# A change to a kernel

A Trainium2 kernel in raw Bass. Each change is traced through the code before it is run; then its result is given, and at the end why.

## The inputs

From the reference program:

~~~python
D_MODEL = 1024
BATCH = 1
SEQ = 512
DEPTH = 2
CHUNK = 64
N_META = 16
D_FF = 2816
N_BRANCH = 3
BRANCH_W = 512
RW_HEADS = 8
RW_HEAD = 64
RW_LORA_W = 64
RW_LORA_A = 64
RW_LORA_G = 128
RW_COLS = 3 * BRANCH_W + RW_LORA_W + RW_LORA_A + RW_LORA_G
RW_GN_EPS = 64e-5
ML_HEADS = 4
ML_HEAD = 128
ML_CONV = 4
ML_CHUNK = 64
ML_COLS = 4 * BRANCH_W + 2 * ML_HEADS
DSA_HEADS = 8
DSA_HEAD = 64
DSA_LATENT = 128
IDX_HEADS = 8
IDX_HEAD = 64
TOPK_MAX = 256
QBLOCK = 128
DSA_COLS = BRANCH_W + DSA_LATENT + IDX_HEADS * IDX_HEAD + IDX_HEAD + IDX_HEADS
GATE_COLS = N_BRANCH * D_MODEL
N_IN = RW_COLS + ML_COLS + DSA_COLS + GATE_COLS
NORM_EPS = 1e-6
kernel_name = "hybrid_rwkv7_mlstm_dsa_macaron_encoder"
_drawn_inputs = setup_inputs
def setup_inputs(seed: int = 0) -> dict:
    key = jax.random.key(seed)
    ks = iter(jax.random.split(key, 32))
    f32 = jnp.float32
    def nrm(shape, scale):
        return jax.random.normal(next(ks), shape, f32) * scale
    return {
        "x": nrm((BATCH, SEQ, D_MODEL), 1.0),
        "meta_tokens": nrm((N_META, D_MODEL), 1.0),
        "norm_gain": 1.0 + nrm((DEPTH, 6, D_MODEL), 0.02),
        "ffn_w_in": nrm((DEPTH, 2, D_MODEL, 2 * D_FF), D_MODEL ** -0.5),
        "ffn_w_out": nrm((DEPTH, 2, D_FF, D_MODEL), D_FF ** -0.5),
        "w_in": nrm((DEPTH, D_MODEL, N_IN), D_MODEL ** -0.5),
        "rw_mu": jax.random.uniform(next(ks), (DEPTH, RW_COLS), f32),
        "rw_w0": jnp.linspace(-6.5, -1.5, BRANCH_W, dtype=f32) + nrm((DEPTH, BRANCH_W), 0.1),
        "rw_w_up": nrm((DEPTH, RW_LORA_W, BRANCH_W), RW_LORA_W ** -0.5),
        "rw_a0": nrm((DEPTH, BRANCH_W), 0.1),
        "rw_a_up": nrm((DEPTH, RW_LORA_A, BRANCH_W), RW_LORA_A ** -0.5),
        "rw_g_up": nrm((DEPTH, RW_LORA_G, BRANCH_W), RW_LORA_G ** -0.5),
        "rw_k_k": 0.85 + nrm((DEPTH, BRANCH_W), 0.02),
        "rw_k_a": 1.0 + nrm((DEPTH, BRANCH_W), 0.02),
        "rw_r_k": nrm((DEPTH, RW_HEADS, RW_HEAD), 0.1),
        "rw_gn_gain": 1.0 + nrm((DEPTH, BRANCH_W), 0.02),
        "rw_gn_bias": nrm((DEPTH, BRANCH_W), 0.02),
        "ml_conv_w": nrm((DEPTH, ML_CONV, 2 * BRANCH_W), ML_CONV ** -0.5),
        "ml_conv_b": nrm((DEPTH, 2 * BRANCH_W), 0.02),
        "ml_i_bias": nrm((DEPTH, ML_HEADS), 0.1),
        "ml_f_bias": jnp.linspace(3.0, 6.0, ML_HEADS, dtype=f32) + nrm((DEPTH, ML_HEADS), 0.1),
        "ml_norm_gain": 1.0 + nrm((DEPTH, BRANCH_W), 0.02),
        "dsa_kv_norm": 1.0 + nrm((DEPTH, DSA_LATENT), 0.02),
        "dsa_w_uk": nrm((DEPTH, DSA_HEADS, DSA_HEAD, DSA_LATENT), DSA_HEAD ** -0.5),
        "dsa_w_uv": nrm((DEPTH, DSA_HEADS, DSA_LATENT, DSA_HEAD), DSA_LATENT ** -0.5),
        "w_branch": nrm((DEPTH, N_BRANCH, BRANCH_W, D_MODEL), BRANCH_W ** -0.5),
        "w_out": nrm((DEPTH, D_MODEL, D_MODEL), D_MODEL ** -0.5),
    }
def setup_inputs(seed=0):
    import zlib
    import numpy as np
    out = dict(_drawn_inputs(seed))
    spreads = {}
    factors = {'rw_k_k': 3.073,
     'rw_gn_gain': 2.938,
     'ml_conv_b': 2.812,
     'ml_i_bias': 64.0,
     'ml_norm_gain': 2.836,
     'dsa_kv_norm': 3.766}
    for name, (base, spread) in spreads.items():
        noise = np.random.default_rng([zlib.crc32(name.encode()), seed]).standard_normal(out[name].shape)
        drawn = base * np.exp(spread * noise) if base else spread * noise
        out[name] = __import__('jax').numpy.asarray(drawn.astype(out[name].dtype))
    for name, factor in factors.items():
        out[name] = (out[name] * factor).astype(out[name].dtype)
    return out
~~~

## The kernel

This version passes the check below. Parts that the changes do not touch are left out, as marked.

~~~python
import math
from contextlib import ExitStack
import numpy as np
import concourse.bass as bass
from concourse import mybir
F32 = mybir.dt.float32
F32R = mybir.dt.float32r
ALU = mybir.AluOpType
ACT = mybir.ActivationFunctionType
AX = mybir.AxisListType.X
ds = bass.ds
P = 128
D_MODEL, SEQ, N_META, DEPTH, D_FF = 1024, 512, 16, 2, 2816
T = SEQ + N_META
H2 = T // 2
KD = D_MODEL // P
# ... lines 17 to 32 left out
G_NORM, G_CONVW, G_CONVB, G_MU, G_W0, G_A0, G_KK, G_KA, G_RK, G_GG, G_GB, G_MLN, G_KVN = (
    0, 48, 80, 88, 102, 106, 110, 114, 118, 122, 126, 130, 134)
G_END = 135
# ... lines 36 to 42 left out
ST_ = [(s, min(P, T - s)) for s in range(0, T, P)]
class Cut:
    def __init__(self, t0):
        self.t0 = t0
# ... lines 47 to 51 left out
WHOLE, TOKENS = Cut(0), Cut(N_META)
# ... lines 53 to 66 left out
def build_program(nc, x, meta_tokens, norm_gain, ffn_w_in, ffn_w_out, w_in, rw_mu, rw_w0, rw_w_up,
# ... lines 68 to 71 left out
    with ctx:
# ... lines 73 to 77 left out
        def S(name):
            if name not in named:
                if len(named) == len(signals):
                    signals.append(sem(f"signal{len(signals)}"))
                named[name] = signals[len(named)]
            return named[name]
        def sb(stack, name, shape, dt=F32, side="left"):
            names[name] = names.get(name, 0) + 1
            return stack.enter_context(nc.sbuf_tensor(f"{name}_{names[name]}", shape, dt, side=side))
        PS = ctx.enter_context(nc.psum_tensor("PS", [P, 8, 512], F32))
# ... lines 88 to 92 left out
        ident = sb(ctx, "ident", [P, P])
# ... lines 94 to 98 left out
        prm = sb(ctx, "prm", [P, G_END])
# ... lines 100 to 153 left out
        class Params:
# ... lines 155 to 183 left out
            def out(self, v, bank):
                v.wait_ge(S("params_turned"), 1)
                nc.vector.tensor_copy(prm[:], bank[:, 0:G_END]).then_inc(S("params"), 1)
        def phase_start(st):
            xt = sb(st, "xt", [P, 5, D_MODEL])
            firstp = Params(st)
            with nc.Block() as block:
# ... lines 191 to 197 left out
                def _(g):
# ... lines 199 to 202 left out
                    g.sem_inc(S("ident"), 1)
# ... lines 204 to 231 left out
                def _(pe):
                    pe.wait_ge(S("ident"), 1)
# ... lines 234 to 259 left out
        class Lead:
            def __init__(self, st, ring, pre, banks, later):
                self.ring, self.pre, self.later = ring, pre, later
                self.rq = sb(st, "rq", [P, 2, 8])
# ... lines 264 to 267 left out
            def gain(self, k):
                return prm[:, self.pre + k:self.pre + k + 1]
            def root(self, act, x):
                act.wait_ge(S("recip"), x + 1)
                nc.scalar.activation(self.rq[:, x], self.rq[:, x], ACT.Sqrt).then_inc(S("rsqrt"), 1)
            def scalar(self, act, between=None):
                nc.scalar.activation(self.rq[:, 0], ones[:, 0:8], ACT.Sqrt).then_inc(S("table"), 1)
# ... lines 275 to 279 left out
                for k in range(KD):
                    act.wait_ge(S("h_new"), k + 1)
                    if self.later:
                        nc.scalar.activation(uh[:, k], h[:, k], ACT.Copy, scale=self.gain(k)).then_inc(S("u_high"), 1)
                    if k >= 2:
                        act.wait_ge(S("h_summed"), k - 1)
                    nc.scalar.activation(self.ring[k % 2], h[:, k], ACT.Square).then_inc(S("squares"), 1)
# ... lines 287 to 291 left out
                else:
                    self.root(act, 1)
                    for k in range(KD):
                        act.wait_ge(S("normed"), k + 1)
                        nc.scalar.activation(uh[:, k], self.ring[k % 4], ACT.Copy).then_inc(S("u_high"), 1)
# ... lines 297 to 305 left out
            def occupy(self, pe, count):
                for _ in range(count):
                    nc.tensor.matmul(self.idle, ones[:], ones[:], start=True, stop=True)
# ... lines 309 to 313 left out
            def tensor_square(self, pe, k):
                pe.wait_ge(S("squares"), k + 1)
                if not self.later:
                    token_square_sums(self.bank, self.ring[k % 2], k == 0, k == KD - 1).then_inc(S("h_summed"), 1)
# ... lines 318 to 323 left out
            def factor(self, v, own, x):
                full = len(ST_) - 1
                m = ST_[full][1]
                rq = self.rq[:, x]
# ... lines 328 to 331 left out
                nc.vector.reciprocal(rq, rq).then_inc(S("recip"), 1)
            def vector(self, v):
# ... lines 334 to 354 left out
                if self.later:
                    own(nc.vector.tensor_scalar(halves(rs[:]), self.wide_sums, 1.0 / D_MODEL, EPS, ALU.mult, ALU.add))
                    v.sem_inc(S("sums_read"), 1)
# ... lines 358 to 361 left out
                def subtract(k):
                    v.wait_ge(S("u_high"), k + 1)
                    nc.vector.tensor_tensor(ul[:, k], self.ring[k % 4], uh[:, k].bitcast(F32), ALU.subtract
                                            ).then_inc(S("u_low"), 1)
                for k in range(KD):
                    if k >= 4:
                        v.wait_ge(S("u_low"), k - 3)
                    nc.vector.scalar_tensor_tensor(out=self.ring[k % 4], in0=h[:, k], scalar=self.gain(k),
# ... lines 370 to 386 left out
        class Out:
            def __init__(self, st, gain, scale, done, cut):
                self.gs = sb(st, "gs", [P, KD])
                self.gain, self.scale, self.done, self.cut = gain, scale, done, cut
            def gains(self, v):
                nc.vector.tensor_scalar(self.gs[:], prm[:, self.gain:self.gain + KD], self.scale, None, ALU.mult
# ... lines 393 to 414 left out
        def phase_ffn(hh, hl, l, which, pre, gain, cut):
            with ExitStack() as st:
# ... lines 417 to 427 left out
                out = Out(st, gain, 0.5, S("unit_done"), cut)
                lead = Lead(st, [hid[:, 0], hid[:, 1]], pre, (6, 4, 0), True)
                nextp = Params(st) if which and l + 1 < DEPTH else None
                with nc.Block() as block:
                    @block.sync
                    def _(sp):
# ... lines 434 to 438 left out
                        for n, (t, k0) in enumerate(first):
# ... lines 440 to 463 left out
                    def _(pe):
# ... lines 465 to 496 left out
                        pe.wait_ge(S("sums_read"), 1)
# ... lines 498 to 521 left out
                        if not nextp:
                            lead.occupy(pe, 5)
# ... lines 524 to 586 left out
                            v.wait_ge(S("gs"), 1)
                            nextp.out(v, PS[:, 0])
            clear()
# ... lines 590 to 596 stand in the diff
            yl = sb(st, "y_low", [P, 4, T], F32R)
            part = sb(st, "part", [P, 2, T])
            high_of = (y0[0], yh, y0[0])
            low_of = (y0[1], yl, y0[1])
            wv = w_in[ds(l, 1)].rearrange("a (k p) n -> p (a k) n", p=P)
# ... lines 602 to 607 stand in the diff
                    if made(s, m) >= 0:
                        units += [("g", s, m, 0), ("g", s, m, 4)]
                    units += [("b", s, m, 0)]
            units += [("o", 0, m, k0) for m in range(KD) for k0 in (0, 4)]
            NU = len(units)
            at_unit = {u: i for i, u in enumerate(units)}
# ... lines 614 to 617 left out
            out = Out(st, gain, 1.0, done, cut)
            with nc.Block() as block:
                @block.sync
                def _(sp):
                    for u, (kind, s, m, k0) in enumerate(units):
# ... lines 623 to 637 left out
                def _(act):
# ... lines 639 to 642 left out
                    def y_high(s, k):
                        if s == 2:
                            act.wait_ge(done, at_unit["b", 0, KD - 1, 0] + 1)
                        nc.scalar.activation(high_of[s][:, k, cut.t0:T], y_of[s][:, k, cut.t0:T], ACT.Copy
                                             ).then_inc(S("y_high"), 1)
                    def gate(s, m):
# ... lines 649 to 651 left out
                        nc.scalar.activation(cut.of(vg[:, n % 4]), gate_ps(n), ACT.Sigmoid).then_inc(act_evac, 1)
                    for u in range(NU + R):
                        if R <= u < NU:
                            high(u)
                        if u < KD:
                            nc.scalar.activation(gates[:, u, cut.t0:T], gates[:, u, cut.t0:T], ACT.Sigmoid).then_inc(S("first_gate"), 1)
                        elif u < KD + EARLY:
                            x = vg[:, u - KD, cut.t0:T]
                            nc.scalar.activation(x, x, ACT.Sigmoid).then_inc(S("first_gate"), 1)
                        if u < R:
                            continue
                        kind, s, m, k0 = units[u - R]
# ... lines 664 to 674 stand in the diff
                        n, q = made(s, m), s * KD + m
                        if kind == "g":
                            if k0 == 0 and n >= 2:
# ... lines 678 to 683 left out
                        else:
# ... lines 685 to 691 left out
                            dst, x, high_, low_, nk = PS[:, 2 * (m % 4):2 * (m % 4) + cut.a, 0:cut.n], k0, mh, ml, KD
# ... lines 693 to 706 left out
                def _(v):
                    own = Chain(v, dve_own)
                    tt = nc.vector.tensor_tensor
                    def y_low(s, k):
# ... lines 711 to 716 stand in the diff
                        v.wait_ge(S("first_gate"), m + 1)
                        tt(cut.of(gates[:, m]), branch_ps(m), cut.of(gates[:, m]), ALU.mult).then_inc(S("multiplied"), 1)
                        if 1 <= m < 5:
                            y_low(1, m - 1)
                    for s in (1, 2):
                        for m in range(KD):
                            n, q = made(s, m), s * KD + m
                            x = gates[:, m, cut.t0:T]
# ... lines 725 to 729 left out
                            factor = vg[:, m % 4]
                            tt(cut.of(part[:, q % 2]), branch_ps(q), cut.of(factor), ALU.mult
                               ).then_inc(S("multiplied"), 1)
                            v.wait_ge(S("multiplied"), q + 1)
                            own(tt(x, x, part[:, q % 2, cut.t0:T], ALU.add))
                            if s == 1 and 1 <= m < 5:
                                y_low(2, m - 1)
                            if s == 2:
                                own(nc.vector.tensor_copy(mh[:, m, cut.t0:T], x))
                                tt(ml[:, m, cut.t0:T], x, mh[:, m, cut.t0:T].bitcast(F32), ALU.subtract).then_inc(S("mixture"), 1)
                    out.add(v)
        def phase_end(st):
            ot = sb(st, "ot", [P, 4, D_MODEL])
            with nc.Block() as block:
                @block.tensor
                def _(pe):
                    for j in range(4):
                        for q in range(2):
# ... lines 748 to 750 left out
                            for f in range(4):
                                last = nc.tensor.transpose(PS[:, n % 4, f * P:(f + 1) * P],
                                                           h[:, 4 * q + f, N_META + j * P:N_META + (j + 1) * P],
                                                           ident[:])
# ... lines 755 to 767 left out
        def phase_rwkv(pj, pj_dsa, tok, y_of, l, st):
            s1, s2, s3, s4 = (sb(st, f"rw_s{i}", [P, 4, T]) for i in range(4))
            gup = sb(st, "gup", [P, BW])
            rq = sb(st, "rw_rq", [P, 8 * len(ST_)])
# ... lines 772 to 775 left out
            wide = sb(early, "wide", [P, 4, len(ST_), P])
            def widen(wide, name):
                for m in range(4):
                    nc.vector.tensor_copy(
                        wide[:, m].rearrange("p j (b n) -> p j b n", b=2),
                        rq[:].rearrange("p (j c) -> p j c", c=8)[:, :, 2 * m:2 * m + 2].unsqueeze(3)
                        .broadcast_to([P, len(ST_), 2, 64])).then_inc(S(name), 1)
            per_parity = half_ones[:].rearrange("p (a b) -> p a b", b=64)[:, :, 0]
            r_, k_, v_ = pj[:, T_R:T_R + 4], pj[:, T_K:T_K + 4], pj[:, T_V:T_V + 4]
            yb, a_, kh = y_of
            fl = lambda t: t.rearrange("p a n -> p (a n)")
            col = lambda c, m: prm[:, c + m:c + m + 1]
# ... lines 788 to 796 left out
            lead = Lead(early, [s4[:, 0], s4[:, 1]], G_NORM + 2 * KD, (0, 2, 6), True)
# ... lines 798 to 806 left out
            with nc.Block() as block:
# ... lines 808 to 824 left out
                def _(v):
                    own = Chain(v, dve_own)
                    nc.vector.tensor_scalar(omm[:], prm[:, G_MU:G_MU + 14], -1.0, 1.0, ALU.mult, ALU.add
                                            ).then_inc(S("omm"), 1)
                    own(nc.vector.tensor_scalar(omka[:], prm[:, G_KA:G_KA + 4], -1.0, 1.0, ALU.mult, ALU.add))
                    lead.vector(v)
                    own(nc.vector.memset(rq[:], 1.0))
# ... lines 832 to 844 left out
                    def mix(i):
# ... lines 846 to 848 left out
                        own(nc.vector.scalar_tensor_tensor(
                            out=pj[:, t, 1:T], in0=raw[:, i % RAW, 0:T - 1], scalar=col(G_MU, t), in1=pj[:, t, 1:T],
# ... lines 851 to 866 left out
                    own(token_sums_out(rq, 2, 1e-24, 0.0, ALU.max, ALU.add))
                    nc.vector.reciprocal(rq[:], rq[:]).then_inc(S("kappa_recip"), 1)
# ... lines 869 to 890 left out
                    ends = full(s2)[:, :, :, CH - 1:CH].broadcast_to([P, 4, NFULL, CH])
                    last_end = s2[:, :, T - 1:T].broadcast_to([P, 4, T - NFULL * CH])
# ... lines 893 to 903 left out
                def _(act):
                    def sigmoid(i):
# ... lines 906 to 908 left out
                        nc.scalar.activation(halves(dst), slot(i), ACT.Sigmoid, bias=col(c, m)
# ... lines 910 to 912 left out
                    def copied(i):
                        t = ORDER[i]
                        act.wait_ge(S("d_out"), i + 1)
                        nc.scalar.activation(pj[:, t], raw[:, i % RAW], ACT.Copy, scale=omm[:, t:t + 1]
                                             ).then_inc(S("copied"), 1)
                    def after(given):
                        if given % KD == 0 and given <= KD * nrw:
                            copied(given // KD - 1)
                        dense.after(act, given, False)
                    def first_high(act, k):
                        if k in (None, 0, 1):
                            dense.after(act, 0, False, {None: 2, 0: 3, 1: 4}[k])
                        if k in (5, 6, 7):
                            dense.after(act, 4 * (k - 4), False)
# ... lines 927 to 929 left out
                    after(16)
                    act.wait_ge(S("mixed"), 1)
                    nc.scalar.activation(th[64:P], pj[64:P, T_WA], ACT.Copy)
                    nc.scalar.activation(th[0:64], pj[0:64, T_WA], ACT.Tanh).then_inc(S("th"), 1)
                    for given in range(20, 44, 4):
                        after(given)
                    after(44)
                    sigmoid(0)
                    sigmoid(1)
                    after(48)
                    sigmoid(2)
                    sigmoid(3)
                    after(52)
                    sigmoid(4)
                    sigmoid(5)
                    after(56)
                    sigmoid(6)
                    sigmoid(7)
                    after(60)
                    act.wait_ge(S("mixed"), 6)
                    nc.scalar.activation(pj[:, T_G], pj[:, T_G], ACT.Sigmoid)
                    after(64)
                    act.wait_ge(S("kappa"), 4)
                    nc.scalar.activation(s4[:], kh, ACT.Square).then_inc(S("kappa_squares"), 1)
                    after(68)
                    after(72)
# ... lines 956 to 964 left out
                    nc.scalar.activation(rq[:], rq[:], ACT.Sqrt).then_inc(S("kappa_rsqrt"), 1)
# ... lines 966 to 970 left out
                def _(pe):
# ... lines 972 to 992 left out
                    pe.wait_ge(S("sums_read"), 1)
# ... lines 994 to 1038 left out
            with nc.Block() as block:
# ... lines 1040 to 1045 left out
                def _(v):
                    tt = nc.vector.tensor_tensor
                    nc.vector.memset(state[:, 0], 0.0).then_inc(S("state"), 1)
                    for g in range(NG + 1):
                        p = g - 1
                        if g < NG:
# ... lines 1052 to 1055 left out
                            tt(below[:], near_ps[:, :, 1],
                               masks[:, 2].unsqueeze(1).broadcast_to([P, 4, 64]), ALU.mult).then_inc(S("below"), 1)
                            v.wait_ge(S("near"), g + 1)
                            tt(za[:], near[:, :, 0], eye2[:].unsqueeze(1).broadcast_to([P, 4, 64]), ALU.add).then_inc(S("first_factor"), 1)
# ... lines 1060 to 1074 left out
                        if g and LEN[p] == CH:
                            v.wait_ge(S("doubled"), g)
                            v.wait_ge(S("x0"), g)
                            tt(x1[:], xps, x0[:], ALU.add).then_inc(S("x1"), 1)
                        if g < NG:
                            v.wait_ge(S("fourth_made"), 2 * g + 2)
                            v.wait_ge(S("first_factor"), g + 1)
                            tt(zb[:], zps, za[:], ALU.add).then_inc(S("second_factor"), 1)
                        if g and LEN[p] == CH:
                            v.wait_ge(S("solved"), g)
                            v.wait_ge(S("x1"), g)
                            tt(x2[:], xps, x1[:], ALU.add).then_inc(S("x2"), 1)
                        if g < NG:
                            v.wait_ge(S("eighth_made"), g + 1)
                            v.wait_ge(S("second_factor"), g + 1)
                            tt(za[:], zps, zb[:], ALU.add).then_inc(S("third_factor"), 1)
                        if g and g < NG:
                            v.wait_ge(S("state_made"), g)
                            v.wait_ge(S("faded"), g)
                            tt(state[:, g % 2], sps, faded[:], ALU.add).then_inc(S("state"), 1)
                        if g < NG:
                            v.wait_ge(S("inverse_made"), g + 1)
                            v.wait_ge(S("third_factor"), g + 1)
                            tt(inv[:], zps, za[:], ALU.add).then_inc(S("inverse"), 1)
# ... lines 1099 to 1341 left out
            with nc.Block() as block:
# ... lines 1343 to 1346 left out
                def _(v):
# ... lines 1348 to 1365 left out
                    def gated(m):
                        v.wait_ge(S("joined"), m + 1)
                        v.wait_ge(S("gates"), m + 1)
# ... lines 1369 to 1380 left out
                    nc.vector.reciprocal(rq[:], rq[:]).then_inc(S("var_recip"), 1)
# ... lines 1382 to 1393 left out
                def _(act):
# ... lines 1395 to 1398 left out
                    nc.scalar.activation(rq[:], rq[:], ACT.Sqrt).then_inc(S("var_rsqrt"), 1)
                @block.tensor
                def _(pe):
# ... lines 1402 to 1424 left out
                    def gates(m):
# ... lines 1426 to 1448 left out
        class Dense:
# ... lines 1450 to 1546 left out
            def after(self, act, given, whole=True, upto=None):
# ... lines 1548 to 1556 left out
        def phase_dsa(pj, tok, of_ml, y_of, l, st):
# ... lines 1558 to 1593 left out
            with nc.Block() as block:
# ... lines 1595 to 1604 left out
                def _(pe):
                    def index(j, hd):
# ... lines 1607 to 1612 left out
                        for k0, k1 in spans(t0 + n):
                            last = nc.tensor.matmul(flat(2 * q)[0:n, k0:k1], pj[QI + hd // 2][b:b + 64, t0:t0 + n],
                                                    pj[KI][b:b + 64, k0:k1], start=True, stop=True)
                        last.then_inc(S("index"), 1)
                    def logits(j, hd):
# ... lines 1618 to 1623 left out
                        for k0, k1 in spans(t0 + n):
                            last = nc.tensor.matmul(flat(2 * q)[0:n, k0:k1], qlat[:, hd, t0:t0 + n],
                                                    pj[CKV][:, k0:k1], start=True, stop=True)
                        last.then_inc(S("logits"), 1)
                    def turn(j, hd):
# ... lines 1629 to 1633 left out
                        for m in list(range(1, j + 1)) + [0]:
# ... lines 1635 to 1638 left out
                            last = nc.tensor.transpose(dst, lg[0:n, e % 3, k0:k0 + kn], ident[0:n, 0:n])
# ... lines 1640 to 1660 left out
                    for hd in range(H):
# ... lines 1662 to 1664 left out
                        for a in range(2):
                            last = nc.tensor.matmul(PS[:, 2 * m + a, 0:H2], wuk[b:b + 64, hd // 2],
                                                    pj[Q0 + hd // 2][b:b + 64, a * H2:(a + 1) * H2],
# ... lines 1668 to 1672 left out
                    for j, (t0, n) in enumerate(QT):
                        nc.tensor.matmul(PS[0:n, j], pj[CKV][:, t0:t0 + n], wuv[:].rearrange("p a d -> p (a d)"),
# ... lines 1675 to 1679 left out
                    for j, (t0, n) in enumerate(QT):
# ... lines 1681 to 1700 left out
                def _(act):
# ... lines 1702 to 1735 left out
                    def values_out(j, a):
                        t0, n = QT[j]
                        act.wait_ge(S("value_made"), j * H // 2 + a + 1)
                        nc.scalar.activation(y_of[2][:, a, t0:t0 + n], PS[:, 5, 0:n], ACT.Copy).then_inc(S("y"), 1)
# ... lines 1740 to 1742 left out
                    for hd in range(H):
# ... lines 1744 to 1747 left out
                        if hd == 3:
                            dense.after(act, 0)
                    dense.after(act, START[0])
                    for j, (t0, n) in enumerate(QT):
                        if j + 1 < NQ:
                            if j == 0:
                                relus(0, 0)
                                relus(0, 1)
                                dense.after(act, START[0] + START[1])
# ... lines 1757 to 1760 left out
                            else:
                                dense.after(act, sum(START))
# ... lines 1763 to 1767 left out
                        for hd in range(H):
# ... lines 1769 to 1775 left out
                            dense.after(act, given_after[j * H + hd])
# ... lines 1777 to 1780 left out
                def _(v):
# ... lines 1782 to 1805 left out
                    nc.vector.scalar_tensor_tensor(out=ckv, in0=ckv, scalar=prm[:, G_KVN:G_KVN + 1], in1=rs[:],
                                                   op0=ALU.mult, op1=ALU.mult).then_inc(S("ckv"), 1)
                    dense.lows(v, dense.RING)
                    for j, (t0, n) in enumerate(QT):
                        own(nc.vector.tensor_scalar(wi[0:n, j], tok[0:n, j, 0:H], 512.0 ** -0.5, None, ALU.mult))
                    own(nc.vector.memset(bias[:, 0, 0:N_META], 0.0))
                    for j, (t0, n) in enumerate(QT):
# ... lines 1813 to 1815 left out
                    for j, (t0, n) in enumerate(QT):
# ... lines 1817 to 1851 left out
                        if more:
                            nk1 = sum(QT[j + 1])
                            b1 = bias[:, (j + 1) % 2]
# ... lines 1855 to 1861 stand in the diff
            cv0 = sb(st, "cv0", [P, T])
            vt = sb(st, "vt", [P, NS, BW])
            weights = sb(st, "weights", [P, T])
# ... lines 1865 to 1868 left out
            one4 = ones[0:4, 0:1].broadcast_to([4, T])
# ... lines 1870 to 1872 left out
            ss = sb(st, "ss", [P, 2, T])
            tmp4, bsum, msum = nmb[0:4, H - 1], ss[0:4, 1], ss[0:4, 0]
            den, floor = (sb(st, n, [P, 4 * len(ST_)]) for n in ("den", "floor"))
# ... lines 1876 to 1882 stand in the diff
                cut.of(gates[:, EARLY + t] if t < KD - EARLY else vg[:, t - (KD - EARLY)]), ps, ACT.Copy)
            dense = Dense(st, w_in[ds(l, 1)].rearrange("a (k p) n -> p (a k) n", p=P),
                          [((0, C_GATE + P * (EARLY + t), P),) for t in range(KD)], put, (6, 2, 6, 2, 6, 6, 6, 6), ring=ring, ahead=branch_blocks(l)[0:4], cut=cut)
# ... lines 1886 to 1893 left out
            OUT_FIRST, OUT_REST = PS[:, 3, 0:P], (PS[:, 4], PS[:, 5])
            SCORE_BANK = (0, 2, 0, 1, 2)
            sums = lambda hd: OUT_REST[hd % 2][:, 0:4 * NS]
# ... lines 1897 to 1903 stand in the diff
            def score_out(i, j0, j1):
                return (flat(0)[:, SHIFT + j0:SHIFT + j1] if i == 0 else
                        PS[:, SCORE_BANK[i], j0 - P:j1 - P])
            def value_out(hd, j0, j1):
                return OUT_FIRST[:, j0:j1] if j1 <= P else OUT_REST[hd % 2][:, j0 - P + 112:j1 - P + 112]
            with nc.Block() as block:
                @block.sync
                def _(sp):
                    for c, src in enumerate((ml_i_bias, ml_f_bias)):
# ... lines 1913 to 1916 left out
                def _(pe):
                    def scores(e):
                        hd, i = steps[e]
                        s0, n = ST_[i]
# ... lines 1921 to 1928 left out
                    def values(e):
                        hd, i = steps[e]
                        s0, n = ST_[i]
# ... lines 1932 to 1934 left out
                        if i == 0 and hd >= 2:
                            pe.wait_ge(S("sums_read"), hd - 1)
# ... lines 1937 to 1941 left out
                    def column_sums(dst, src, hd, name):
                        for j, (t0, n) in enumerate(ST_):
# ... lines 1944 to 1952 left out
                    def occupy(count):
                        for _ in range(count):
                            nc.tensor.matmul(PS[:, 6, 0:P], ones[:], ones[:], start=True, stop=True,
                                             skip_group_check=True)
                    def spread_factor(hd):
                        pe.wait_ge(S("factor"), hd + 1)
                        for j, (t0, n) in enumerate(ST_):
                            last = nc.tensor.matmul(flat(H_SPREAD[hd])[:, t0:t0 + n],
                                                    rq[0:n, 4 * j + hd:4 * j + hd + 1].broadcast_to([n, P]),
                                                    ident[0:n, 0:n], start=True, stop=True)
                        last.then_inc(S("h_spread"), 1)
                    for g in range(2):
                        for j, (t0, n) in enumerate(QT):
                            b, c = (1, 0) if j == 4 else (0, t0)
                            last = nc.tensor.transpose(PS[0:4, 2 * g + b, c:c + n], tok[0:n, j, 8 + 4 * g:12 + 4 * g],
                                                       ident[0:n, 0:n])
                    last.then_inc(S("gates_turned"), 1)
                    for j, (t0, n) in enumerate(ST_):
                        if j >= 4:
                            pe.wait_ge(S("v_out"), j - 3)
                        for m in range(4):
                            last = nc.tensor.transpose(PS[0:n, 4 + j % 4, m * P:(m + 1) * P],
                                                       vg[:, m, t0:t0 + n], ident[:])
                        last.then_inc(S("v_turned"), 1)
                    pe.wait_ge(S("v_out"), 4)
                    occupy(10)
# ... lines 1979 to 1982 left out
                    for j, (t0, n) in enumerate(ST_):
                        last = nc.tensor.transpose(PS[0:n, 0, 4 * j:4 * j + 4], tmp4[:, t0:t0 + n], ident[0:4, 0:4])
# ... lines 1985 to 2004 left out
                    for j, (t0, n) in enumerate(ST_):
                        last = nc.tensor.transpose(PS[0:n, 3, 4 * j:4 * j + 4], bsum[:, t0:t0 + n], ident[0:4, 0:4])
# ... lines 2007 to 2009 left out
                    for e, (hd, i) in enumerate(steps):
# ... lines 2011 to 2020 left out
                    spread_factor(0)
                    dense.blocks(pe, TAIL // 2)
                    square_sums(H - 1)
                    spread_factor(1)
# ... lines 2025 to 2033 stand in the diff
                    own(g.memset(triangle[:], 0.0))
                    g.affine_select(out=triangle[:], in_=triangle[:], compare_op=ALU.is_ge, fill=NEG, base=0,
                                    pattern=[[1, P]], channel_multiplier=-1).then_inc(S("triangle"), 1)
                    for u in range(dense.units):
                        dense.low(g, u)
                    for u in range(dense.units, dense.all_units - 1):
# ... lines 2040 to 2045 stand in the diff
                @block.vector
                def _(v):
                    own = Chain(v, dve_own)
                    tt = nc.vector.tensor_tensor
                    def convolve(m):
                        w, dst = tile(m), convolved(m)
                        own(nc.vector.tensor_scalar(
                            dst, pj[:, m], prm[:, G_CONVW + 24 + w:G_CONVW + 25 + w],
                            prm[:, G_CONVB + w:G_CONVB + w + 1], ALU.mult, ALU.add))
                        for back in (1, 2, 3):
                            c = G_CONVW + 8 * (3 - back) + w
                            own(nc.vector.scalar_tensor_tensor(
                                out=dst[:, back:T], in0=pj[:, m, 0:T - back], scalar=prm[:, c:c + 1],
# ... lines 2059 to 2083 left out
                    for j, (t0, n) in enumerate(ST_):
# ... lines 2085 to 2087 left out
                    for t in (den, floor, rq):
# ... lines 2089 to 2091 left out
                    def decay(e):
                        hd, i = steps[e]
                        s0, n = ST_[i]
# ... lines 2095 to 2110 left out
                    def read_sums(hd):
# ... lines 2112 to 2114 left out
                        both(rq, hsums(hd), hd)
                        v.sem_inc(S("sums_read"), 1)
                    def normalizer(first, last):
                        d, f, r = (t[:].rearrange("p (j h) -> p j h", h=H)[:, :, first:last] for t in (den, floor, rq))
                        own(tt(f, f, d, ALU.max))
                        own(nc.vector.tensor_scalar(d, d, -1.0, None, ALU.mult))
                        own(tt(d, f, d, ALU.max))
                        own(nc.vector.reciprocal(d, d))
                        own(nc.vector.tensor_scalar(r, r, 1.0 / P, None, ALU.mult))
                        own(tt(r, r, d, ALU.mult))
                        own(tt(r, r, d, ALU.mult))
                        own(nc.vector.tensor_scalar(r, r, EPS, None, ALU.add))
                        own(nc.vector.reciprocal(r, r))
                        v.sem_inc(S("h_recip"), 1)
                    def factor(hd):
                        r = rq[:, hd::4]
                        tt(r, r, den[:, hd::4], ALU.mult).then_inc(S("factor"), 1)
                    def normalized(hd):
# ... lines 2133 to 2139 stand in the diff
                    v.wait_ge(S("triangle"), 1)
                    decay(0)
                    decay(1)
# ... lines 2143 to 2146 left out
                    for e, (hd, i) in enumerate(steps):
                        if e + 2 < len(steps):
                            decay(e + 2)
                        s0, n = ST_[i]
# ... lines 2151 to 2157 left out
                        if i:
# ... lines 2159 to 2161 left out
                            tt(total, total, ss[0:n, e % 2, s0:T], ALU.add
# ... lines 2163 to 2170 left out
                    normalized(0)
                    read_sums(H - 1)
                    normalizer(H - 1, H)
# ... lines 2174 to 2181 stand in the diff
                    def v_out(j):
                        n = ST_[j][1]
                        act.wait_ge(S("v_turned"), j + 1)
# ... lines 2185 to 2190 left out
                    dense.after(act, 0, upto=1)
                    act.wait_ge(S("gates_in"), 1)
                    own(nc.scalar.activation(msum[:], gf[:], ACT.Abs))
                    own(nc.scalar.activation(msum[:], msum[:], ACT.Exp, scale=-1.0))
                    own(nc.scalar.activation(msum[:], msum[:], ACT.Ln, bias=1.0))
# ... lines 2196 to 2202 stand in the diff
                    nc.scalar.activation(bsum, bsum, ACT.Exp).then_inc(S("floor_exp"), 1)
                    dense.after(act, 16)
# ... lines 2205 to 2207 left out
                    for m in range(8):
                        if m < 6:
                            dense.after(act, 20 + 4 * m)
                        silu(m)
                    def first_out(hd):
                        act.wait_ge(S("summed"), NS * hd + 1)
                        nc.scalar.activation(hy[:, hd, 0:P], OUT_FIRST, ACT.Copy).then_inc(S("first_out"), 1)
                    def sums_out(hd):
                        act.wait_ge(S("summed"), NS * (hd + 1))
                        nc.scalar.activation(hy[:, hd, P:T], value_out(hd, P, T), ACT.Copy).then_inc(S("sums_out"), 1)
                        act.wait_ge(S("first_out"), hd + 1)
                        act.wait_ge(S("sums_out"), hd + 1)
                        nc.scalar.activation(hq(hd), hy[:, hd], ACT.Square).then_inc(S("h_squares"), 1)
                    def root(first, last, count):
                        act.wait_ge(S("h_recip"), count)
                        r = rq[:].rearrange("p (j h) -> p j h", h=H)[:, :, first:last]
                        nc.scalar.activation(r, r, ACT.Sqrt).then_inc(S("h_rsqrt"), 1)
                    for e, (hd, i) in enumerate(steps):
                        s0, n = ST_[i]
# ... lines 2227 to 2239 left out
                        if e:
                            dense.after(act, given[e - 1], upto=dense.units)
# ... lines 2242 to 2244 left out
                    dense.after(act, given[-1])
                    for k in range(4):
                        nc.scalar.activation(y0[0][:, k, cut.t0:T], y_of[0][:, k, cut.t0:T], ACT.Copy
                                             ).then_inc(S("y_high"), 1)
                    dense.after(act, KD * dense.tiles)
# ... lines 2250 to 2255 left out
        for l in range(DEPTH):
            after = WHOLE if l + 1 < DEPTH else TOKENS
            def ffn(which, gain, cut):
                with ExitStack() as st:
                    hh = sb(st, "hidden_high", [P, KF, T], F32R)
                    hl = sb(st, "hidden_low", [P, KF, T], F32R)
                    phase_ffn(hh, hl, l, which, G_NORM + KD * 4 * which, gain, cut)
            ffn(0, G_NORM + KD, WHOLE)
            with ExitStack() as outer:
                y_dsa = sb(outer, "y_dsa", [P, 4, T])
                y_of = (fo[:, 0:4], fo[:, 4:8], y_dsa[:])
                tok = sb(outer, "tok", [P, 5, 16], side="right")
                gates = sb(outer, "gates", [P, KD, T])
                with ExitStack() as late:
                    with ExitStack() as front:
                        kv = sb(front, "kv_dsa", [P, 2, T])
                        pj_dsa = ([gates[:, t] for t in range(4)] + [kv[:, 0]] + [gates[:, 4 + t] for t in range(4)] +
                                  [kv[:, 1]])
                        with ExitStack() as st:
                            pj = sb(st, "pj_rw", [P, 14, T])
# ... lines 2276 to 2293 stand in the diff
                    debug(nc, "y_dsa", y_dsa, l)
# ... lines 2295 to 2301 stand in the diff
        run(phase_end)
_INS = ["x", "meta_tokens", "norm_gain", "ffn_w_in", "ffn_w_out", "w_in", "rw_mu", "rw_w0", "rw_w_up", "rw_a0",
        "rw_a_up", "rw_g_up", "rw_k_k", "rw_k_a", "rw_r_k", "rw_gn_gain", "rw_gn_bias", "ml_conv_w", "ml_conv_b",
# ... lines 2305 to 2318 left out
~~~

## The check

Each version is built for the chip and then run in the instruction-level simulator with its race detector on. The run must end, and the outputs must be finite and agree with the reference within bounds. A version can fail by a data race, a semaphore race, a deadlock, NaN or inf, wrong values, a read of memory that it has not written, or a refusal by the build. The simulator fills memory that was never written with NaN and refuses most reads of bytes that still belong to an earlier tile. The race detector takes semaphore waits and drains, with what follows from them, as order. Queue order serves between TensorE's matmuls and transposes, except in the row-tile case below; on another engine it does not order a compute instruction's write after an earlier compute instruction's read, whatever the distance. It also counts as data races, when nothing orders them, two engines on one PSUM bank and 32-partition quadrant, reads included; two matmuls from different row tiles of one tiling mode into one bank and quadrant; and two Pool instructions in which different Q7 cores both read or both write the same 16 partitions, the cores being counted from each operand's start partition. A wait on an engine's compute instruction covers its earlier compute instructions. Most reads of SBUF or PSUM bytes last written under another tensor's name are refused, padding included.

## Change 1, to the kernel above

~~~diff
--- before.py
+++ after.py
@@ -590,7 +590,7 @@
         def branch_blocks(l):
             wb = w_branch[ds(l, 1)].rearrange("a g (k p) n -> p (a g k) n", p=P)
             return [wb[:, 0:4, m * P:(m + 1) * P] for m in range(KD)]
-        def phase_merge(gates, vg, y0, y_of, mh, ml, ring, l, gain, cut, st):
+        def phase_merge(gates, vg, y0, y_of, mh, ml, rq, o_gate, ring, l, gain, cut, st):
             R = 4
             W, WH, WL = ring
             yh = sb(st, "y_high", [P, 4, T], F32R)
@@ -602,6 +602,8 @@
             wo = w_out[ds(l, 1)].rearrange("a (k p) n -> p (a k) n", p=P)
             wb = w_branch[ds(l, 1)].rearrange("a g (k p) n -> p (a g k) n", p=P)
             made = lambda s, m: (s - 1) * KD + m - EARLY
+            hy = y_of[1]
+            factor_of = lambda hd: PS[:, 2 * (hd - 2):2 * (hd - 2) + 2].rearrange("p a n -> p (a n)")[:, 0:T]
             units = [("b", 0, m, 0) for m in range(KD)]
             for s in (1, 2):
                 for m in range(KD):
@@ -664,11 +666,17 @@
                         if kind == "g" and k0:
                             gate(s, m)
                         if kind == "b" and s < 2 and m < 4:
+                            if s == 0 and m >= 2:
+                                act.wait_ge(S("last_heads"), m - 1)
                             y_high(s + 1, m)
                         if kind == "o" and k0:
                             out.put(act, m, u - R + 1)
                 @block.tensor
                 def _(pe):
+                    for j, (t0, n) in enumerate(ST_):
+                        last = nc.tensor.matmul(factor_of(3)[:, t0:t0 + n], rq[0:n, 4 * j + 3:4 * j + 4].broadcast_to([n, P]),
+                                                ident[0:n, 0:n], start=True, stop=True)
+                    last.then_inc(S("last_spread"), 1)
                     for u, (kind, s, m, k0) in enumerate(units):
                         if u >= R:
                             pe.wait_ge(S("split"), u - R + 1)
@@ -711,6 +719,13 @@
                         v.wait_ge(S("y_high"), 4 * (s - 1) + k + 1)
                         tt(low_of[s][:, k, cut.t0:T], y_of[s][:, k, cut.t0:T], high_of[s][:, k, cut.t0:T].bitcast(F32),
                            ALU.subtract).then_inc(S("y_low"), 1)
+                    for hd in (2, 3):
+                        if hd == 3:
+                            v.wait_ge(S("last_spread"), 1)
+                        own(tt(hy[:, hd], hy[:, hd], factor_of(hd), ALU.mult))
+                        nc.vector.scalar_tensor_tensor(
+                            out=hy[:, hd], in0=hy[:, hd], scalar=prm[:, G_MLN + hd:G_MLN + hd + 1], in1=o_gate[:, hd - 2],
+                            op0=ALU.mult, op1=ALU.mult).then_inc(S("last_heads"), 1)
                     out.gains(v)
                     for m in range(KD):
                         v.wait_ge(done, at_unit["b", 0, m, 0] + 1)
@@ -1855,7 +1870,7 @@
                             own(nc.vector.tensor_scalar(b1[:, 0:nk1], score[:, 0:nk1], TAKEN, NEG,
                                                         ALU.not_equal, ALU.mult))
                             own(nc.vector.memset(b1[0:64, nk1 - 64:nk1], NEG))
-        def phase_mlstm(pj, vg, tok, gates, y_of, y0, ring, l, cut, st):
+        def phase_mlstm(pj, o_gate, vg, tok, gates, y_of, y0, rq, ring, l, cut, st):
             H = 4
             MO = 8
             NS = len(ST_)
@@ -1876,7 +1891,6 @@
             tile = lambda m: m // 2 + 4 * (m % 2)
             convolved = lambda m: pj[:, m - 1] if m else cv0[:]
             hq = lambda hd: convolved(2 * hd)
-            rq = sb(st, "ml_rq", [P, 4 * len(ST_)])
             flat = lambda b: PS[:, b:b + 2].rearrange("p a n -> p (a n)")
             hy = y_of[1]
             put = lambda act, t, ps: nc.scalar.activation(
@@ -1897,7 +1911,7 @@
             hsums = lambda hd: OUT_REST[hd % 2][:, 32:32 + 4 * NS]
             pair = lambda b: PS[:, b:b + 2, 0:H2]
             SPREAD = (4, 0, 4, 0)
-            H_SPREAD = (0, 2, 0, 4)
+            H_SPREAD = (0, 2, 0)
             rest = ST_[-1][1]
             def spans(j0):
                 return ((0, P), (P, T)) if j0 == 0 else ((j0, T),)
@@ -2025,9 +2039,7 @@
                     pe.wait_ge(S("h_normed"), 1)
                     spread_factor(2)
                     pe.wait_ge(S("d_out"), dense.tiles)
-                    occupy(6)
-                    pe.wait_ge(S("sums_read"), H)
-                    spread_factor(3)
+                    occupy(8)
                 @block.gpsimd
                 def _(g):
                     own = Chain(g, pool_own)
@@ -2040,6 +2052,8 @@
                         dense.low(g, u)
                     for k in range(4):
                         g.wait_ge(S("y_high"), k + 1)
+                        if k == 1:
+                            g.wait_ge(S("h_recip"), 2)
                         g.tensor_tensor(y0[1][:, k, cut.t0:T], y_of[0][:, k, cut.t0:T],
                                         y0[0][:, k, cut.t0:T].bitcast(F32), ALU.subtract)
                     dense.low(g, dense.all_units - 1)
@@ -2133,7 +2147,8 @@
                         v.wait_ge(S("h_spread"), hd + 1)
                         own(tt(hy[:, hd], hy[:, hd], flat(H_SPREAD[hd])[:, 0:T], ALU.mult))
                         v.sem_inc(S("h_normed"), 1)
-                        v.wait_ge(S("o_gate"), 1)
+                        if hd == 0:
+                            v.wait_ge(S("o_gate"), 1)
                         nc.vector.scalar_tensor_tensor(
                             out=hy[:, hd], in0=hy[:, hd], scalar=prm[:, G_MLN + hd:G_MLN + hd + 1], in1=pj[:, MO + hd],
                             op0=ALU.mult, op1=ALU.mult)
@@ -2174,8 +2189,6 @@
                     normalized(1)
                     v.wait_ge(S("h_rsqrt"), 2)
                     factor(H - 1)
-                    normalized(2)
-                    normalized(3)
                 @block.scalar
                 def _(act):
                     own = Chain(act, act_own)
@@ -2196,7 +2209,8 @@
                     act.sem_inc(S("softplus"), 1)
                     dense.after(act, 0)
                     dense.after(act, 4)
-                    nc.scalar.activation(pj[:, MO:MO + 4], pj[:, MO:MO + 4], ACT.Sigmoid).then_inc(S("o_gate"), 1)
+                    nc.scalar.activation(pj[:, MO:MO + 2], pj[:, MO:MO + 2], ACT.Sigmoid).then_inc(S("o_gate"), 1)
+                    nc.scalar.activation(o_gate[:], o_gate[:], ACT.Sigmoid)
                     dense.after(act, 8)
                     dense.after(act, 12)
                     act.wait_ge(S("floor_log"), 1)
@@ -2276,18 +2290,20 @@
                             phase_rwkv(pj, pj_dsa, tok, y_of, l, st)
                             clear()
                         vg = sb(outer, "vg", [P, EARLY, T], side="right")
-                        pj_ml = sb(late, "pj_ml", [P, 12, T], side="right")
+                        o_gate = sb(outer, "o_gate", [P, 2, T], side="right")
+                        pj_ml = sb(late, "pj_ml", [P, 10, T], side="right")
                         of_ml = ([pj_ml[:, 2 * t] for t in range(4)] + [pj_ml[:, 2 * t + 1] for t in range(4)] +
                                  [vg[:, t] for t in range(4)] +
-                                 [pj_ml[:, 8 + t] for t in range(4)])
+                                 [pj_ml[:, 8 + t] for t in range(2)] + [o_gate[:, t] for t in range(2)])
                         with ExitStack() as st:
                             phase_dsa(pj_dsa, tok, of_ml, y_of, l, st)
                         clear()
                     ring = tuple(sb(outer, n, [P, 4, 4, P], dt)
                                  for n, dt in (("W", F32), ("W_high", F32R), ("W_low", F32R)))
                     y0 = tuple(sb(outer, n, [P, 4, T], F32R) for n in ("y0_high", "y0_low"))
+                    ml_rq = sb(outer, "ml_rq", [P, 4 * len(ST_)])
                     with ExitStack() as st:
-                        phase_mlstm(pj_ml, vg, tok, gates, y_of, y0, ring, l, after, st)
+                        phase_mlstm(pj_ml, o_gate, vg, tok, gates, y_of, y0, ml_rq, ring, l, after, st)
                     clear()
                 if debug is not None:
                     debug(nc, "fo", fo, l)
@@ -2295,7 +2311,7 @@
                 mh = sb(outer, "mixed_high", [P, KD, T], F32R)
                 ml = sb(outer, "mixed_low", [P, KD, T], F32R)
                 with ExitStack() as st:
-                    phase_merge(gates, vg, y0, y_of, mh, ml, ring, l, G_NORM + 3 * KD, after, st)
+                    phase_merge(gates, vg, y0, y_of, mh, ml, ml_rq, o_gate, ring, l, G_NORM + 3 * KD, after, st)
                 clear()
             ffn(1, G_NORM + 5 * KD, after)
         run(phase_post_norm)
~~~

### Trace

1. The hunks in order.
- `phase_merge` gains `rq, o_gate`, plus `hy = y_of[1]` and `factor_of(hd)`: banks 0-1 for head 2, banks 2-3 for head 3, flattened and cut to T = 528.
- Merge scalar: a wait on `last_heads` before `y_high(1, m)` for m = 2, 3.
- Merge tensor: five matmuls from `rq` and `ident` into `factor_of(3)`, then `last_spread`.
- Merge vector: heads 2 and 3 of `hy` are scaled and gated, each incrementing `last_heads`.
- `phase_mlstm`: new parameters `o_gate`, `rq`; the local `ml_rq` goes; `H_SPREAD` loses its fourth entry.
- Mlstm tensor: `spread_factor(3)` and its wait go; `occupy(6)` becomes `occupy(8)`.
- Mlstm Pool: at k = 1, a wait for `h_recip` 2.
- Mlstm vector: `o_gate` is awaited only at head 0; `normalized(2)` and `normalized(3)` go.
- Mlstm scalar: the sigmoid is split between `pj[:, 8:10]` and `o_gate`.
- Caller: `o_gate` [P,2,T] on the right, `pj_ml` of 10 tiles, `ml_rq` on `outer`, and new call arguments.

2. Who writes `o_gate`, and under that name? `of_ml` previously had entries 12..15 at `pj_ml[:, 8..11]`. Now entries 12, 13 are `pj_ml[:, 8]`, `pj_ml[:, 9]`, and 14, 15 are `o_gate[:, 0]`, `o_gate[:, 1]`. `phase_dsa` fills them through `of_ml`, and the sigmoid in mlstm covers all of `o_gate`. Merge reads `in1=o_gate[:, hd - 2]`, so head 2 takes tile 0 and head 3 tile 1, the former tiles 10 and 11. The mapping is right. The second sigmoid has no increment, but its reader is in the next block, past the block end and `clear()`.

3. Does a removed wait leave the gates exposed inside mlstm? The vector order is `normalized(0)` and then `normalized(1)`. Head 0 waits for `o_gate` 1, whose sigmoid covers both `pj[:, 8]` and `pj[:, 9]`. Head 1 follows on the same engine after that wait, so it is covered. Printed uses of `pj` reach 7 through the convolution and 9 through `MO + hd`. Use of tile 10 or 11 in the left-out lines cannot be ruled on.

4. Is `rq` ready for the head 3 spread in merge? Mlstm vector ends with `v.wait_ge(S("h_rsqrt"), 2)` and `factor(H - 1)`, which writes `rq[:, 3::4]`: columns 3, 7, 11, 15, 19. Merge reads `rq[0:n, 4 * j + 3:4 * j + 4]` for j = 0..4, the same columns. `ml_rq` lives on `outer`, so it survives the inner stack. The block boundary separates writer and reader, and PE no longer needs `factor` 4.

5. Are the matmuls legal? For j = 0 the moving operand is `ident[0:128, 0:128]`, output columns 0:128 of bank 2. j = 3 ends at 512. j = 4 has n = 16 and writes columns 512:528 of the flat view, which are bank 3 columns 0:16. No output crosses a 2 KiB bank, and each has `start=True`. The stationary operand is [n, 128], so all 128 partitions are written. Each range is disjoint and none accumulates, so clearing of has-written bits (the Trainium skill's PSUM page) loses no data.

6. Does head 2's factor survive into merge? `spread_factor(2)` writes `flat(0)`, banks 0-1, after `h_normed` 1, so head 0's read is past. After it, PE waits for `d_out` and `occupy(8)` writes only `PS[:, 6, 0:P]`. The dense banks are 6 and 2 pairs, so 0-1 stay intact. `factor_of(2)` is `PS[:, 0:2]` flattened: the same banks under the same tensor name. The spread is complete at the block's end, so no semaphore is needed in merge for it.

7. Can PE in merge overwrite banks 0-3 before the vector engine has read them? PE issues the head 3 spread and then units 0..3, `("b", 0, m, 0)`, with no `split` wait shown for u < R. The outputs go to `branch_ps(m)`, whose definition lies in left-out lines 614 to 617. Printed facts: the gate side waits at `n >= 2`, so gates have two slots of two banks; `part[:, q % 2]` and the per-unit `multiplied` fit two branch slots. That makes four banks for each kind. If branches hold 4-7, branches 0 and 1 miss the factors, and gates come only after the eight branches of s = 0, of which the later ones need the vector engine's `multiplied`, issued after the heads. If branches held 0-3, this would be a race. The printed lines do not settle which; this is the main residual risk.

8. Is the vector head 2 read in collision with the PE head 3 write? The read is in banks 0-1, the write in banks 2-3. These are different banks. For head 3, `v.wait_ge(S("last_spread"), 1)` covers all five matmuls, since a wait on the last covers earlier ones.

9. Data order on `hy`. `own(tt(hy...))` precedes `scalar_tensor_tensor`, as in `normalized`, where the same chain orders the read after the write. The result increments `last_heads` to 1 for head 2 and 2 for head 3. Scalar at s = 0, m = 2 waits for 2 - 1 = 1, and m = 3 for 2. `y_high(1, 0)` and `(1, 1)` read heads finished in mlstm. `y_low(1, 2)` at m = 3 waits for `y_high` 3, which follows `last_heads` 1. All are ordered. With TOKENS the cut readers take a subset of the full T written.

10. Deadlock in merge? PE's spread waits for nothing, vector head 3 waits only for PE, and scalar waits only for vector. No cycle arises. `last_spread` and `last_heads` only rise, each by compute instructions of one engine, so there is no semaphore race on them; `clear()` resets between phases.

11. Deadlock from the Pool wait in mlstm? `h_recip` 2 comes from `normalizer(H - 1, H)`, after `normalized(0)` and `read_sums(H - 1)`. Those need `spread_factor(0)`, `dense.blocks(pe, TAIL // 2)` and `square_sums(H - 1)`. Pool has already issued `dense.low` for every u below `dense.units` and up to `all_units - 2` before the k loop. The one left, `all_units - 1`, is a block `ahead` for merge, which PE in mlstm does not multiply. Scalar reaches `y_high` 1..4 without waiting for Pool's subtraction in the printed lines. So `h_recip` 2 does not depend on Pool past k = 0, and no cycle is seen. The wait only delays.

12. Does `H_SPREAD[3]` still get indexed? `spread_factor` and `normalized` are called with 0, 1, 2 and with 0, 1. Index 3 is gone from the printed calls.

13. Stacks and space. On the right: tok, vg, o_gate, then `pj_ml` on `late`, released last in, first out. Mlstm's total is unchanged apart from placement. Merge keeps 4224 + 80 = 4304 bytes more. Named merge tensors: y_dsa 8448, tok 320, gates 16896, vg (four tiles) 8448, ring 24576, y0 16896, mh and ml 33792, st about 21152, new 4304, together 134832. With h, uh, ul, fo at 16896 each if all are persistent, 202416; small constants add a few KiB against about 208 KiB. It appears to fit, though the persistent part is not fully printed.

14. Weighing. Mapping, lifetimes, counts and bank spans close. The riskiest new access is the vector read of `factor_of(2)` and `factor_of(3)` beside PE's first branch matmuls; `last_spread` closes the write-to-read side, and the two-slot structure indicates banks 4-7 for branches. Second is the space in merge. The forecast is a pass, with a PSUM race as the main alternative.

Verdict before the run: it passes the check (chance of passing: 80 in 100).

### Result

The version passed the check. It also gave the right result on a Trainium2 chip.

## Why change 1 passed

A near version read memory that it had not written, or went out of bounds:

~~~text
RuntimeError: Attempt to read data for sbuf tensor o_gate_1 (id: 104) accessed memory that's potentially conflicting with
  - pj_ml_1 (line 86, 
~~~

From that version to this one:

~~~diff
--- before.py
+++ after.py
@@ -1871,5 +1871,5 @@
                                                         ALU.not_equal, ALU.mult))
                             own(nc.vector.memset(b1[0:64, nk1 - 64:nk1], NEG))
-        def phase_mlstm(pj, vg, tok, gates, y_of, y0, rq, ring, l, cut, st):
+        def phase_mlstm(pj, o_gate, vg, tok, gates, y_of, y0, rq, ring, l, cut, st):
             H = 4
             MO = 8
@@ -2210,5 +2210,6 @@
                     dense.after(act, 0)
                     dense.after(act, 4)
-                    nc.scalar.activation(pj[:, MO:MO + 4], pj[:, MO:MO + 4], ACT.Sigmoid).then_inc(S("o_gate"), 1)
+                    nc.scalar.activation(pj[:, MO:MO + 2], pj[:, MO:MO + 2], ACT.Sigmoid).then_inc(S("o_gate"), 1)
+                    nc.scalar.activation(o_gate[:], o_gate[:], ACT.Sigmoid)
                     dense.after(act, 8)
                     dense.after(act, 12)
@@ -2290,8 +2291,9 @@
                             clear()
                         vg = sb(outer, "vg", [P, EARLY, T], side="right")
-                        pj_ml = sb(late, "pj_ml", [P, 12, T], side="right")
+                        o_gate = sb(outer, "o_gate", [P, 2, T], side="right")
+                        pj_ml = sb(late, "pj_ml", [P, 10, T], side="right")
                         of_ml = ([pj_ml[:, 2 * t] for t in range(4)] + [pj_ml[:, 2 * t + 1] for t in range(4)] +
                                  [vg[:, t] for t in range(4)] +
-                                 [pj_ml[:, 8 + t] for t in range(4)])
+                                 [pj_ml[:, 8 + t] for t in range(2)] + [o_gate[:, t] for t in range(2)])
                         with ExitStack() as st:
                             phase_dsa(pj_dsa, tok, of_ml, y_of, l, st)
@@ -2302,7 +2304,6 @@
                     ml_rq = sb(outer, "ml_rq", [P, 4 * len(ST_)])
                     with ExitStack() as st:
-                        phase_mlstm(pj_ml, vg, tok, gates, y_of, y0, ml_rq, ring, l, after, st)
+                        phase_mlstm(pj_ml, o_gate, vg, tok, gates, y_of, y0, ml_rq, ring, l, after, st)
                     clear()
-                o_gate = sb(outer, "o_gate", [P, 2, T], side="right")
                 if debug is not None:
                     debug(nc, "fo", fo, l)
~~~

The easiest place to break is the life of head 2's and head 3's output gates. They used to sit in the last two tiles of `pj_ml`, which lives on `late` and ends before `phase_merge`. Merge now reads them as `in1=o_gate[:, hd - 2]`, so the bytes must be written under a name that outlives `late`.

`o_gate = sb(outer, "o_gate", [P, 2, T], side="right")` is taken before `pj_ml`, and `of_ml` ends in `[o_gate[:, t] for t in range(2)]`, so `phase_dsa` fills that tensor by name. `nc.scalar.activation(o_gate[:], o_gate[:], ACT.Sigmoid)` finishes it inside `phase_mlstm`.

The near version kept `pj_ml` at 12 tiles, filled the gates as `pj_ml[:, 8 + t]`, and allocated `o_gate` only after `late` had closed. The new tensor reused right-side bytes last written as `pj_ml_1`. The message names that pair: a read of `o_gate_1` conflicting with `pj_ml_1`. The reading instruction is cut off; it is likely merge's `scalar_tensor_tensor` for head 2. The deciding rule is the check's: most reads of SBUF or PSUM bytes last written under another tensor's name are refused, this one among them.

The trace in hindsight. The forecast was right. Step 2 decided it: it traced `of_ml` entries 14 and 15 to `o_gate`, the mapping and name that the near version lacked. Step 13 added the allocation order on the right side.

Step 7 rested on left-out lines: that branches hold banks 4-7 was inferred from slot counts, since `branch_ps` is not printed. Step 13's persistent part was likewise assumed. Step 11 leaned on unprinted waits of the scalar and tensor engines.

The pass settles these for the check: no PSUM race between the early branch matmuls and the factor reads, enough space, and no cycle through `h_recip` 2. The chip run gave the right result.

To carry over. When a consumer moves to a later phase, check that its operand is allocated on a stack that outlives the move and before its producer runs, and that the producer writes it under that same name.
